# A change to a kernel

A Trainium2 kernel in Tile for eight cores. Each change is traced through the code before it is run; then its result is given, and at the end why.

## The inputs

From the reference program:

~~~python
D_MODEL = 1024
BATCH = 1
SEQ = 512
DEPTH = 2
HEAD_DIM = 64
A_HEADS = 8
A_KV_HEADS = 2
B_GROUPS = ((128, 1), (512, 4), (2048, 16))
B_HEADS_PER_GROUP = 4
B_HEADS = len(B_GROUPS) * B_HEADS_PER_GROUP
GRID_W = 64
ROPE_THETA = 10000.0
Q_BLOCK = 128
N_EXPERTS = 16
N_GROUPS = 4
EXPERTS_PER_GROUP = N_EXPERTS // N_GROUPS
TOP_K = 2
D_EXPERT = 256
LN_EPS = 1e-5
RMS_EPS = 1e-6
DN_ALPHA = (2.0 * DEPTH) ** 0.25
DN_BETA = (8.0 * DEPTH) ** -0.25
A_Q = A_HEADS * HEAD_DIM
A_KV = A_KV_HEADS * HEAD_DIM
B_W = B_HEADS * HEAD_DIM
B_OUT = B_HEADS_PER_GROUP * HEAD_DIM
N_IN = A_Q + 2 * A_KV + 3 * B_W + 2 * D_MODEL
IN_SPLITS = (A_Q, A_Q + A_KV, A_Q + 2 * A_KV, A_Q + 2 * A_KV + B_W,
             A_Q + 2 * A_KV + 2 * B_W, A_Q + 2 * A_KV + 3 * B_W)
kernel_name = "hybrid_gqa_dilated_moe_encoder"
_drawn_inputs = setup_float32
def setup_float32(seed: int = 0) -> dict:
    key = jax.random.key(0)
    ks = jax.random.split(key, 24)
    f32 = jnp.float32
    n = lambda k, shape, sc: jax.random.normal(k, shape, f32) * sc
    d = D_MODEL
    return {
        "x": n(ks[0], (BATCH, SEQ, d), 1.0),
        "c": n(ks[1], (BATCH, d), 1.0),
        "w_ada": n(ks[2], (DEPTH, d, 6 * d), 0.5 * d ** -0.5),
        "b_ada": n(ks[3], (DEPTH, 6 * d), 0.02),
        "w_in": n(ks[4], (DEPTH, d, N_IN), d ** -0.5),
        "q_norm_g": 1.0 + n(ks[5], (DEPTH, HEAD_DIM), 0.02),
        "k_norm_g": 1.0 + n(ks[6], (DEPTH, HEAD_DIM), 0.02),
        "w_branch_a": n(ks[7], (DEPTH, A_Q, d), A_Q ** -0.5),
        "w_branch_b": n(ks[8], (DEPTH, B_OUT, d), B_OUT ** -0.5),
        "w_out": n(ks[9], (DEPTH, d, d), DN_BETA * d ** -0.5),
        "ln1_g": 1.0 + n(ks[10], (DEPTH, d), 0.02),
        "ln1_b": n(ks[11], (DEPTH, d), 0.02),
        "w_router": n(ks[12], (d, N_EXPERTS), d ** -0.5),
        "router_bias": n(ks[13], (N_EXPERTS,), 0.01),
        "w_exp_gate": n(ks[14], (DEPTH, N_EXPERTS, d, D_EXPERT), d ** -0.5),
        "w_exp_up": n(ks[15], (DEPTH, N_EXPERTS, d, D_EXPERT), d ** -0.5),
        "w_exp_down": n(ks[16], (DEPTH, N_EXPERTS, D_EXPERT, d), DN_BETA * D_EXPERT ** -0.5),
        "ln2_g": 1.0 + n(ks[17], (DEPTH, d), 0.02),
        "ln2_b": n(ks[18], (DEPTH, d), 0.02),
    }
def setup_float32(seed=0):
    import zlib
    import numpy as np
    out = dict(_drawn_inputs(seed))
    spreads = {}
    factors = {'b_ada': 4.042, 'q_norm_g': 25.739, 'k_norm_g': 25.245, 'router_bias': 3.338}
    for name, (base, spread) in spreads.items():
        noise = np.random.default_rng([zlib.crc32(name.encode()), seed]).standard_normal(out[name].shape)
        drawn = base * np.exp(spread * noise) if base else spread * noise
        out[name] = __import__('jax').numpy.asarray(drawn.astype(out[name].dtype))
    for name, factor in factors.items():
        out[name] = (out[name] * factor).astype(out[name].dtype)
    return out
def setup_inputs():
    return {k: jnp.asarray(v).astype(jnp.bfloat16) for k, v in setup_float32(0).items()}
~~~

## The kernel

This version passes the check below. Parts that the changes do not touch are left out, as marked.

~~~python
import numpy as np
import ml_dtypes
import concourse.bass as bass
from concourse import mybir
BF = mybir.dt.bfloat16
F32 = mybir.dt.float32
ALU = mybir.AluOpType
ACTF = mybir.ActivationFunctionType
AX = mybir.AxisListType
G = [list(range(8))]
ALPHA = float((2.0 * 2) ** 0.25)
LN_EPS = 1e-5
RMS_EPS = 1e-6
def input_shard_spec():
    return {}
def _consts():
    bf = ml_dtypes.bfloat16
    ident = np.eye(128, dtype=np.float32).astype(bf)
    r = np.arange(4)[None, :]
    m = np.arange(128)[:, None]
    t = 4 * m + r
    row = (t // 64).astype(np.float32)
    col = (t % 64).astype(np.float32)
    inv = (10000.0 ** (-np.arange(0, 32, 2, dtype=np.float32) / 32)).astype(np.float32)
    ang = np.concatenate([row[..., None] * inv, col[..., None] * inv], -1)
    cos = np.repeat(np.cos(ang), 2, axis=-1)
    sin = np.repeat(np.sin(ang), 2, axis=-1)
    sgn = np.tile(np.array([-1.0, 1.0], np.float32), 32)
    sin = sin * sgn
    rope = np.stack([cos, sin], 1)
    rope = rope.astype(np.float32)
    BIG = 1e30
# ... lines 33 to 54 left out
    sel = sel.astype(bf)
    return ident, rope, dtab, sl, sel
def kernel(tc, ins, outs):
    nc = tc.nc
# ... lines 59 to 67 left out
    V, S, P_, T, SY = nc.vector, nc.scalar, nc.gpsimd, nc.tensor, nc.sync
    import contextlib
    with contextlib.ExitStack() as es:
        cp = es.enter_context(tc.sbuf_pool(name="const", bufs=1))
# ... lines 72 to 74 left out
        def psA(dt=F32, shape=(128, 512)):
            return pp.tile(list(shape), dt, tag="psA", bufs=4, name="psA")
        def psB(dt=F32, shape=(128, 512)):
            return pp.tile(list(shape), dt, tag="psB", bufs=4, name="psB")
        DEP = mybir.DependencyInfo(mybir.DependencyClass.Sync, mybir.DependencyReason.DATA)
        def after(dmas, inst):
            for x in dmas:
                tc.add_manual_dep(x.ins, inst.ins.name, DEP, reason="load order")
        vec0 = cp.tile([104, 128], BF, name="vec0")
        vec1 = cp.tile([64, 128], BF, name="vec1")
        ident = cp.tile([128, 128], BF, name="ident")
        S.dma_start(out=vec0[0:8, :], in_=ins["c"][0].rearrange("(k p) -> k p", p=128))
        S.dma_start(out=ident[:], in_=ident_d[:, :])
        S.dma_start(out=vec0[8:104, :], in_=ins["b_ada"][:, :].rearrange("l (k p) -> (l k) p", p=128))
        xo = ap.tile([64, 1024], BF, tag="xo", bufs=1, name="xo")
        SY.dma_start(out=xo[:], in_=ins["x"][0].rearrange("(h i r) d -> h r i d", h=2, r=4)
                     [bass.ds(pid % 2, 1), bass.ds(pid // 2, 1)].rearrange("a b i d -> (a b i) d"))
        wa0 = ap.tile([128, 8, 256], BF, tag="actt", bufs=1, name="wa0")
        w_ada = ins["w_ada"]
        SY.dma_start(out=wa0[:], in_=w_ada[0][:, bass.ds(pid * 256, 256)].rearrange("(k p) n -> p k n", p=128))
        gqk = cp.tile([128, 2, 2, 64], BF, name="gqk")
        def small_loads():
            r = []
            for l in range(2):
                for i, nm in enumerate(["q_norm_g", "k_norm_g"]):
                    r.append(S.dma_start(out=gqk[:, l, i, :], in_=ins[nm][l].unsqueeze(0).to_broadcast([128, 64])))
            for i, nm in enumerate(["ln1_g", "ln2_g", "ln1_b", "ln2_b"]):
                r.append(S.dma_start(out=vec1[16 * i:16 * i + 16, :], in_=ins[nm][:, :].rearrange("l (k p) -> (l k) p", p=128)))
            return r
        w_in = ins["w_in"]
        W = [dict(), dict()]
        def qkv_tiles(l):
            d = W[l]
            d["tok"] = wp.tile([128, 8, 384], BF, tag="wtok", bufs=1, name="wtok")
            d["ft"] = wp.tile([128, 8, 384], BF, tag="wft", bufs=1, name="wft")
        def load_slices(l, which, cols):
            src = w_in[l].rearrange("(k p) n -> p k n", p=128)
            r = []
            for o, c in cols:
                r.append(SY.dma_start(out=W[l][which][:, :, o:o + 64], in_=src[:, :, bass.ds(c, 64)]))
            return r
        j_, kv_ = pid % 4, pid // 4
        def load_ft(l, sl=slice(0, 6)):
            return load_slices(l, "ft", [(256, j_ * 64 + 1536), (320, j_ * 64 + 1792), (0, j_ * 64 + 768),
                                         (64, j_ * 64 + 1024), (128, j_ * 64 + 1280), (192, j_ * 64 + 2048)][sl])
        def load_tok(l):
            return load_slices(l, "tok", [(0, pid * 64), (64, kv_ * 64 + 512), (128, kv_ * 64 + 640), (192, j_ * 64 + 2304)])
        def load_v(l):
            return load_slices(l, "tok", [(256, j_ * 64 + 2560), (320, j_ * 64 + 2816)])
        def load_gate(l):
            d = W[l]
            d["gt"] = wp.tile([128, 8, 256], BF, tag="wgt", bufs=1, name="wgt")
            src = w_in[l].rearrange("(k p) n -> p k n", p=128)
            return [SY.dma_start(out=d["gt"][:, :, 128 * i:128 * i + 128], in_=src[:, :, bass.ds(pid * 128 + (3072 + 1024 * i), 128)])
                    for i in range(2)]
        def load_out(l):
            d = W[l]
            d["pa"] = wp.tile([128, 4, 1024], BF, tag="wpa", bufs=1, name="wpa")
            d["pb"] = wp.tile([128, 4, 1024], BF, tag="wpb", bufs=1, name="wpb")
            d["wo"] = wp.tile([128, 8, 1024], BF, tag="wo", bufs=1, name="wo")
            r = [SY.dma_start(out=d["pa"][:], in_=ins["w_branch_a"][l].rearrange("(p q) n -> p q n", q=4))]
            for h in range(2):
                r.append(SY.dma_start(out=d["pb"][64 * h:64 * h + 64], in_=ins["w_branch_b"][l].rearrange("(p q) n -> p q n", q=4)))
            wsrc = ins["w_out"][l].rearrange("(k p) n -> p k n", p=128)
            for h in range(4):
                r.append(SY.dma_start(out=d["wo"][:, :, 256 * h:256 * h + 256], in_=wsrc[:, :, 256 * h:256 * h + 256]))
            return r
        def load_moe(l):
            d = W[l]
            d["wg"] = wp.tile([128, 2, 8, 256], BF, tag="wg", bufs=1, name="wg")
            d["wu"] = wp.tile([128, 2, 8, 256], BF, tag="wu", bufs=1, name="wu")
            d["wd"] = wp.tile([128, 2, 2, 1024], BF, tag="wd", bufs=1, name="wd")
            r = []
            for e in range(2):
                for nm, key in (("w_exp_gate", "wg"), ("w_exp_up", "wu")):
                    r.append(SY.dma_start(out=d[key][:, e], in_=ins[nm][l][bass.ds(pid * 2 + e, 1)].rearrange("a (k p) n -> p (a k) n", p=128)))
            for e in range(2):
                r.append(SY.dma_start(out=d["wd"][:, e], in_=ins["w_exp_down"][l][bass.ds(pid * 2 + e, 1)].rearrange("a (k p) n -> p (a k) n", p=128)))
            return r
        qkv_tiles(0)
        rope = ap.tile([128, 2, 4, 64], F32, tag="ys", bufs=3, name="rope")
        dtab = ap.tile([128, 2, 768], BF, tag="Sb", bufs=2, name="dtab")
        slp = cp.tile([128, 3], F32, name="slp")
        wr = cp.tile([128, 8, 16], BF, name="wr")
        rb = cp.tile([64, 16], BF, name="rb")
        sel = cp.tile([16, 256], BF, name="sel")
        load_tok(0)
        early, late = load_ft(0, slice(0, 2)), []
        late.append(SY.dma_start(out=rope[:], in_=rope_d[:, :, :, :]))
        late += load_ft(0, slice(2, 6))
        late += load_v(0)
        late.append(SY.dma_start(out=slp[:], in_=sl_d[:, :, :][bass.ds(pid, 1)].rearrange("a p n -> p (a n)")))
        late.append(SY.dma_start(out=dtab[:], in_=dtab_d[:, :, :, :][bass.ds(pid // 4, 1)].rearrange("a p r n -> p (a r) n")))
        late += load_gate(0)
        wa1 = wp.tile([128, 8, 512], BF, tag="wg", bufs=1, name="wa1")
        late.append(SY.dma_start(out=wa1[:], in_=w_ada[0][:, bass.ds(pid * 512 + 2048, 512)].rearrange("(k p) n -> p k n", p=128)))
        lo = load_out(0)
        late += lo[:5]
        later = lo[5:]
        later.append(SY.dma_start(out=sel[:], in_=sel_d[:, :, :][bass.ds(pid, 1)].rearrange("a p n -> p (a n)")))
        later.append(SY.dma_start(out=wr[:], in_=ins["w_router"][:, :].rearrange("(k p) n -> p k n", p=128)))
        later.append(SY.dma_start(out=rb[:], in_=ins["router_bias"][:].unsqueeze(0).to_broadcast([64, 16])))
        onesm = cp.tile([128, 128], BF, name="onesm")
        V.memset(onesm[:], 1.0 / 1024)
        mhalf = cp.tile([128, 64], F32, name="mhalf")
        P_.memset(mhalf[:], -0.5)
        ct = cp.tile([8, 128], F32, name="ct")
        cth = cp.tile([8, 128], F32, name="cth")
        S.activation(cth[:], vec0[0:8, :], ACTF.Tanh, scale=0.5)
        P_.tensor_scalar(ct[:], cth[:], 0.5, 0.5, op0=ALU.mult, op1=ALU.add)
        P_.tensor_tensor(vec0[0:8, :], ct[:], vec0[0:8, :], op=ALU.mult)
        pv0 = psB(BF, (128, 104))
        T.transpose(pv0[:], vec0[:], ident[0:104, 0:104])
        vT0 = cp.tile([128, 104], BF, name="vT0")
        S.copy(vT0[:], pv0[:])
        mod = cp.tile([128, 2, 48], F32, name="mod")
        def mod_part(wt, ncol, dst, bias, name, defer=False):
            pm = psB(F32, (128, ncol))
            for c in range(ncol):
                for k in range(8):
                    T.matmul(pm[:, c:c + 1], lhsT=wt[:, k, c * 128:(c + 1) * 128], rhs=vT0[:, k:k + 1], start=(k == 0), stop=(k == 7))
            ms = cp.tile([128, ncol], F32, name="ms" + name)
            msi = V.tensor_copy(ms[:], pm[:])
            if name == "a":
                after(early, msi)
            mr = cp.tile([128, 8, ncol], F32, name="mr" + name)
            with tc.collective(replica_groups=G, shared_outs=[mr[:]], sems=1) as cc:
                inc = cc.remote_dma_broadcast_einops(mr[:], ms[:], remote_sem=cc.sems[0], repeat="R p f -> S p R f")
                cc.wait_inc(cc.sems[0], inc, acquire=[mr[:]])
            fin = lambda: V.tensor_tensor(dst, mr[:].rearrange("p r n -> p (r n)"), bias, op=ALU.add)
            return fin if defer else fin()
        bst = cp.tile([64, 2, 6], F32, name="bst")
        for i in range(2):
            V.bn_stats(bst[:, i, :], xo[:, 512 * i:512 * i + 512])
        bag = cp.tile([64, 4], F32, name="bag")
        V.bn_aggr(bag[:, 0:2], bst[:])
        P_.tensor_scalar(bag[:, 2:3], bag[:, 1:2], LN_EPS, None, op0=ALU.add)
        P_.tensor_tensor(bag[:, 3:4], bag[:, 2:3], mhalf[0:64, 0:1], op=ALU.pow)
        xn = ap.tile([64, 1024], BF, tag="tG", bufs=1, name="xn")
        xni = V.tensor_scalar(xn[:], xo[:], bag[:, 0:1], bag[:, 3:4], op0=ALU.subtract, op1=ALU.mult)
        mod_part(wa0, 2, mod[:, 0, 0:16], vT0[:, 8:24], "a")
        sc1p = cp.tile([128, 2, 2, 8], F32, name="sc1p")
        V.tensor_scalar(sc1p[:, 0, 0, :], mod[:, 0, 8:16], 1.0, None, op0=ALU.add)
        pxn, pxm = psA(BF, (128, 5, 64)), psA(BF, (128, 3, 64))
        for k in range(8):
            T.transpose(pxn[:, k, :] if k < 5 else pxm[:, k - 5, :], xn[:, k * 128:(k + 1) * 128], ident[0:64, 0:64])
        xT = ap.tile([128, 8, 64], F32, tag="xT", bufs=1, name="xT")
        def bk(v):
            return v.unsqueeze(2).to_broadcast([128, 8, 64])
        def bt(v):
            return v.unsqueeze(1).to_broadcast([128, 8, 64])
        NS = {}
        def ln_setup():
            pv1 = psB(BF, (128, 64))
            T.transpose(pv1[:], vec1[:], ident[0:64, 0:64])
            lnv = cp.tile([128, 4, 2, 8], F32, name="lnv")
            S.activation(lnv[:], pv1[:].rearrange("p (a l k) -> p a l k", a=4, l=2), ACTF.Copy)
            lv = lnv[:].rearrange("p (c w) l k -> p c (w l) k", c=2)
            g, b = lv[:, 0], lv[:, 1]
            pr = cp.tile([128, 2, 4, 8], BF, name="pr")
            P_.tensor_copy(pr[:, 0], b)
            P_.tensor_copy(pr[:, 1], g)
            svs = cp.tile([128, 4, 8, 6], BF, name="svs")
            P_.memset(svs[:], 1.0 / 1024)
            P_.tensor_scalar(svs[:, :, :, 1], pr[:, 1], 1.0 / 1024, None, op0=ALU.mult)
            ag = cp.tile([128, 2, 4, 8], F32, name="ag")
            P_.tensor_scalar(ag[:, 0], g, ALPHA, None, op0=ALU.mult)
            P_.tensor_scalar(ag[:, 1], b, ALPHA, None, op0=ALU.mult)
            yield
            p0 = psB(F32, (128, 64))
            T.matmul(p0[:], lhsT=onesm[:], rhs=pr[:].rearrange("p a n k -> p (a n k)"), start=True, stop=True)
            scl = cp.tile([128, 5, 4], F32, name="scl")
            V.reduce_sum(scl[:, 0:2, :].rearrange("p a n -> p (a n)"), p0[:].rearrange("p (a k) -> p a k", k=8), axis=AX.X)
            bc = cp.tile([128, 4, 8], F32, name="bc")
            P_.tensor_tensor(bc[:], b, scl[:, 0, :].unsqueeze(2).to_broadcast([128, 4, 8]), op=ALU.subtract)
            pq = cp.tile([128, 3, 4, 8], BF, name="pq")
            P_.tensor_tensor(pq[:, 0], g, g, op=ALU.mult)
            P_.tensor_tensor(pq[:, 1], g, bc[:], op=ALU.mult)
            P_.tensor_tensor(pq[:, 2], bc[:], bc[:], op=ALU.mult)
            yield
            p1 = psB(F32, (128, 96))
            T.matmul(p1[:], lhsT=onesm[:], rhs=pq[:].rearrange("p a n k -> p (a n k)"), start=True, stop=True)
            V.reduce_sum(scl[:, 2:5, :].rearrange("p a n -> p (a n)"), p1[:].rearrange("p (a k) -> p a k", k=8), axis=AX.X)
            nsc = cp.tile([128, 5, 4], F32, name="nsc")
            P_.tensor_scalar(nsc[:], scl[:], -1.0, None, op0=ALU.mult)
            P_.tensor_scalar(svs[:, :, :, 2], pq[:, 0], 2.0 / 1024, None, op0=ALU.mult)
            P_.tensor_scalar(svs[:, :, :, 3], pq[:, 1], 2.0 / 1024, None, op0=ALU.mult)
            P_.tensor_scalar(svs[:, :, :, 5], pq[:, 0], 1.0 / 1024, None, op0=ALU.mult)
            n2 = cp.tile([128, 4], F32, name="n2")
            P_.tensor_scalar(n2[:], scl[:, 3, :], -2.0, None, op0=ALU.mult)
            NS.update(scl=scl, nsc=nsc, n2=n2, svs=svs, ag=ag, g=g, b=b, bc=bc)
        def row_consts(G_, B_, S_, sh, name):
            Vx = cp.tile([128, 8, 14], BF, name="Vx" + name)
            V.memset(Vx[:], 0.0)
            for j, v in enumerate((G_, B_, S_)):
                if v is None:
                    continue
                V.tensor_copy(Vx[:, :, j], v)
                V.tensor_tensor(Vx[:, :, 4 + j], v, Vx[:, :, j], op=ALU.subtract)
            V.tensor_copy(Vx[:, :, 8:11], Vx[:, :, 0:3])
            V.tensor_copy(Vx[:, :, 12], sh)
            V.tensor_tensor(Vx[:, :, 13], sh, Vx[:, :, 12], op=ALU.subtract)
            pt = psB(BF, (14, 8, 128))
            for k in range(8):
                T.transpose(pt[:, k, :], Vx[:, k, :], ident[:])
            rc = ap.tile([14, 8, 128], BF, tag="rc", bufs=4, name="rc")
            S.activation(rc[:], pt[:], ACTF.Copy)
            return rc
        def ln_consts(which, l, lm, wm):
            n = 2 * which + l
            nm = "%d" % n
            g, b = NS["g"][:, n], NS["b"][:, n]
            if lm is None:
                return g, row_consts(g, None, None, b, nm), None, None
            o = 0 if wm == 0 else 24
            Sv, sh = sc1p[:, lm, wm, :], mod[:, lm, o:o + 8]
            Gv = cp.tile([128, 2, 8], F32, name="Gv" + nm)
            V.tensor_tensor(Gv[:, 0], g, Sv, op=ALU.mult)
            V.tensor_tensor(Gv[:, 1], NS["bc"][:, n], Sv, op=ALU.mult)
            rh = row_consts(Gv[:, 0], Gv[:, 1], Sv, sh, nm + "h")
            return Gv[:, 0], rh, NS["ag"][:, 0, n], lambda: row_consts(NS["ag"][:, 0, n], None, None, NS["ag"][:, 1, n], nm + "x")
        def affine(Q, sc, tG, rc, out, split, dep=None):
            cf = ap.tile([64, 16], BF, tag="cf", bufs=2, name="cf")
            cq = ap.tile([64, 4], F32, tag="cq", bufs=2, name="cq")
            V.memset(cf[:, 12:14], 1.0)
            i0 = V.tensor_scalar(cf[:, 0:8].rearrange("p (a q) -> p a q", q=4), Q.unsqueeze(1).to_broadcast([64, 2, 4]), sc, None, op0=ALU.mult)
            i1 = V.tensor_scalar(cq[:], Q, sc, None, op0=ALU.mult)
            if dep is not None:
                after([i0, i1], dep)
            V.tensor_tensor(cf[:, 8:12], cq[:], cf[:, 0:4], op=ALU.subtract)
            pr_ = psB(BF, (14, 64))
            T.transpose(pr_[:], cf[:, 0:14], ident[0:64, 0:64])
            pR = psB(F32, (128, 64))
            T.matmul(pR[:], lhsT=cf[:, 3:4].to_broadcast([64, 128]), rhs=ident[0:64, 0:64], start=True, stop=False)
            T.matmul(pR[:], lhsT=cf[:, 11:12].to_broadcast([64, 128]), rhs=ident[0:64, 0:64], start=False, stop=True)
            rows = ap.tile([14, 64], BF, tag="rows", bufs=2, name="rows")
            ri = S.activation(rows[:], pr_[:], ACTF.Copy)
            if split:
                after([S.preload_act_table_set("exp_and_others")], ri)
            yield
            pc = [psA(F32, (128, 4, 64)) for _ in range(2)]
            for k in range(8):
                T.matmul(pc[k // 4][:, k % 4, :], lhsT=rc[:, k, :], rhs=rows[:], start=True, stop=True)
            for i in range(2):
                hs_ = slice(4 * i, 4 * i + 4)
                V.tensor_tensor(tG[:, hs_], tG[:, hs_], pR[:].unsqueeze(1).to_broadcast([128, 4, 64]), op=ALU.mult)
                last = V.tensor_tensor(out[:, hs_], tG[:, hs_], pc[i][:], op=ALU.add)
            yield pc, last
        def ln_chain(emit_pair, xa, gvec, which, l, cst):
            n = 2 * which + l
            Gc, rh, Gx, rx = cst
            t = ap.tile([128, 8, 64], F32, tag="Sb", bufs=2, name="tt")
            st = ap.tile([128, 8, 2, 64], BF, tag="st", bufs=1, name="st")
            tG = ap.tile([128, 8, 64], F32, tag="tG", bufs=1, name="tG")
            ps = psB(F32, (64, 8))
            sv = NS["svs"]
            groups = [(0, 1), (2, 3), (4, 5), (6, 7)] if which == 0 else [(0, 1), (2, 3), (4, 5), (6,), (7,)]
            def stats(ks):
                for k in ks:
                    T.matmul(ps[:, 0:4], lhsT=st[:, k, 0, :], rhs=sv[:, n, k, 0:4], start=(k == 0), stop=(k == 7))
            def stats2():
                for k in range(8):
                    T.matmul(ps[:, 4:6], lhsT=st[:, k, 1, :], rhs=sv[:, n, k, 4:6], start=(k == 0), stop=(k == 7))
            for j, ks in enumerate(groups):
                px = emit_pair(j)
                sl2 = slice(ks[0], ks[-1] + 1)
                for i, k in enumerate(ks):
                    V.scalar_tensor_tensor(t[:, k, :], px[:, i, :], gvec[:, k:k + 1], xa[:, k, :], op0=ALU.mult, op1=ALU.add)
                if which == 0 and j < 3:
                    S.activation(st[:, sl2, 0, :], t[:, sl2, :], ACTF.Copy)
                else:
                    V.tensor_copy(st[:, sl2, 0, :], t[:, sl2, :])
                S.activation(st[:, sl2, 1, :], t[:, sl2, :], ACTF.Square)
                P_.tensor_tensor(tG[:, sl2, :], t[:, sl2, :], Gc[:, sl2].unsqueeze(2).to_broadcast([128, len(ks), 64]), op=ALU.mult)
                if j >= 1:
                    stats(groups[j - 1])
            stats(groups[-1])
            stats2()
            sm = ap.tile([64, 24], F32, tag="sm", bufs=2, name="sm")
            c = lambda i: sm[:, i:i + 1]
            S6 = ap.tile([64, 8], F32, tag="s6", bufs=2, name="s6")
# ... lines 356 to 358 left out
            Q = sm[:, 12:16]
            V.scalar_tensor_tensor(nvar, mu, mu, q, op0=ALU.mult, op1=ALU.subtract)
            S.activation(sd, nvar, ACTF.Sqrt, scale=-1.0, bias=epsc[0:64, :])
            if rx is None:
                V.tensor_scalar(Q[:, 0:1], mu, -1.0, None, op0=ALU.mult)
# ... lines 364 to 366 left out
                hhi = ap.tile([128, 8, 64], BF, tag="hs", bufs=2, name="hs")
                list(affine(Q, r, tG, rh, hhi, False))
                return hhi
            scl, nsc, n2 = NS["scl"], NS["nsc"], NS["n2"]
            V.scalar_tensor_tensor(A, mu, nsc[0:64, 1, n:n + 1], gt, op0=ALU.mult, op1=ALU.add)
            V.scalar_tensor_tensor(u0, mu, scl[0:64, 2, n:n + 1], H2, op0=ALU.mult, op1=ALU.subtract)
            V.scalar_tensor_tensor(C1, mu, n2[0:64, n:n + 1], I2, op0=ALU.mult, op1=ALU.add)
            V.scalar_tensor_tensor(C2, u0, mu, F, op0=ALU.mult, op1=ALU.add)
            V.scalar_tensor_tensor(w, A, A, C2, op0=ALU.mult, op1=ALU.subtract)
            V.memset(Q[:, 1:2], 1.0)
            V.reciprocal(r, sd)
            V.tensor_scalar(m2, w, r, C1, op0=ALU.mult, op1=ALU.subtract)
            V.tensor_scalar(nv2, m2, r, scl[0:64, 4, n:n + 1], op0=ALU.mult, op1=ALU.subtract)
            S.activation(sd2, nv2, ACTF.Sqrt, scale=-1.0, bias=epsc[0:64, :])
            V.scalar_tensor_tensor(Q[:, 0:1], mu, -1.0, r, op0=ALU.mult, op1=ALU.mult)
            V.scalar_tensor_tensor(Q[:, 2:3], A, -1.0, r, op0=ALU.mult, op1=ALU.mult)
            V.tensor_copy(Q[:, 3:4], r)
            V.reciprocal(r2, sd2)
            hhi = ap.tile([128, 8, 64], BF, tag="hs", bufs=2, name="hs")
            _, (pc, hin) = affine(Q, r2, tG, rh, hhi, False)
            xn = ap.tile([128, 8, 64], F32, tag="xT", bufs=1, name="xT")
            Qx = sm[:, 16:20]
            def next_x():
                i0 = P_.tensor_tensor(t[:], t[:], bk(Gx), op=ALU.mult)
                after([i0], hin)
                V.memset(Qx, 0.0)
                V.tensor_scalar(Qx[:, 0:1], mu, -1.0, None, op0=ALU.mult)
                V.memset(Qx[:, 3:4], 1.0)
                yield from affine(Qx, r, t, rx(), xn, True, dep=hin)
            return hhi, tG, pc, hin, xn, next_x
        def gather_h(hhi):
            dst = ap.tile([128, 8, 8, 64], BF, tag="hT", bufs=1, name="hT")
            with tc.collective(replica_groups=G, shared_outs=[dst[:]], sems=2) as cc:
                inc = [cc.remote_dma_broadcast_einops(dst[:, 4 * i:4 * i + 4], hhi[:, 4 * i:4 * i + 4], remote_sem=cc.sems[i], repeat="R p k t -> S p k R t")
                       for i in range(2)]
                for i in range(2):
                    cc.wait_inc(cc.sems[i], inc[i], acquire=[dst[:, 4 * i:4 * i + 4]])
            return dst
        bias = cp.tile([128, 2, 768], F32, name="bias")
        ropel = cp.tile([128, 2, 2, 4, 2, 64], F32, name="ropel")
        def make_rope(eng, l, dep):
            r = []
            for i in range(2):
                gv = gqk[:, l, i, :]
                r.append(eng.tensor_tensor(ropel[:, l, 0, :, i, :], rope[:, 0, :, :], gv.unsqueeze(1).to_broadcast([128, 4, 64]), op=ALU.mult))
                for par in range(2):
                    r.append(eng.tensor_tensor(ropel[:, l, 1, :, i, par::2], rope[:, 1, :, par::2],
                                      gv[:, 1 - par::2].unsqueeze(1).to_broadcast([128, 4, 32]), op=ALU.mult))
            after(r, dep)
        def make_bias(eng, i):
            return [eng.tensor_scalar(bias[:, i, a:b], dtab[:, i, a:b], slp[:, g:g + 1], None, op0=ALU.mult)
                    for g, (a, b) in enumerate(((0, 512), (512, 640), (640, 768)))]
        epsc = cp.tile([128, 1], F32, name="epsc")
        V.memset(epsc[:], LN_EPS)
        sendT = ap.tile([128, 512], BF, name="sendT")
        V.memset(sendT[:], 0.0)
        CST = {}
        for l in range(2):
            d = W[l]
            if l == 0:
                hown_t = ap.tile([128, 8, 64], BF, tag="hs", bufs=2, name="hs")
                for k in range(5, 8):
                    mod_i = S.activation(hown_t[:, k, :], pxm[:, k - 5, :], ACTF.Identity, scale=sc1p[:, 0, 0, k:k + 1], bias=mod[:, 0, k:k + 1])
                hm = ap.tile([128, 8, 64], F32, tag="h2", bufs=1, name="hm")
                V.tensor_tensor(hm[:, 0:5, :], pxn[:], sc1p[:, 0, 0, 0:5].unsqueeze(2).to_broadcast([128, 5, 64]), op=ALU.mult)
                hin = V.tensor_tensor(hown_t[:, 0:5, :], hm[:, 0:5, :], mod[:, 0, 0:5].unsqueeze(2).to_broadcast([128, 5, 64]), op=ALU.add)
                after(small_loads(), mod_i)
                hT = gather_h(hown_t)
                px = psB(BF, (128, 8, 64))
                for k in range(8):
                    T.transpose(px[:, k, :], xo[:, k * 128:(k + 1) * 128], ident[0:64, 0:64])
                xti = V.tensor_scalar(xT[:], px[:], ALPHA, None, op0=ALU.mult)
                after([xti], hin)
# ... lines 440 to 445 left out
            hw = ap.tile([128, 8, 256], BF, tag="hw", bufs=1, name="hw")
# ... lines 447 to 452 left out
            q0 = ap.tile([64, 256], BF, tag="q0", bufs=1, name="q0")
            q1 = ap.tile([64, 256], BF, tag="q1", bufs=1, name="q1")
            q2 = ap.tile([64, 256], BF, tag="q2", bufs=1, name="q2")
            k2 = ap.tile([64, 256], BF, tag="k2", bufs=1, name="k2")
            k0 = ap.tile([64, 512], BF, tag="k0", bufs=1, name="k0")
            k1 = ap.tile([64, 256], BF, tag="k1", bufs=1, name="k1")
            qk_sb = ap.tile([128, 4, 128], BF, tag="qk_sb", bufs=1, name="qk_sb")
            vtok = ap.tile([128, 4, 128], BF, tag="vtok", bufs=1, name="vtok")
            v12 = ap.tile([128, 2, 128], BF, tag="v12", bufs=1, name="v12")
            gs = ap.tile([128, 8, 2, 64], BF, tag="gs", bufs=1, name="gs")
            gr = ap.tile([128, 8, 2, 64], BF, tag="gr", bufs=1, name="gr")
            def tok_mm(hf):
                pA = psA(F32, (128, 2, 256))
                for i in range(2):
                    r = 2 * hf + i
                    for k in range(8):
                        T.matmul(pA[:, i, :], lhsT=hTf[:, k, r * 128:(r + 1) * 128], rhs=tok[:, k, 0:256], start=(k == 0), stop=(k == 7))
                return pA
            def rope_half(hf, pA):
                sq = ap.tile([128, 2, 128], F32, tag="sq", bufs=2, name="sq")
                S.activation(sq[:], pA[:, :, 0:128], ACTF.Square)
                S.activation(vtok[:, 2 * hf:2 * hf + 2, :], pA[:, :, 128:256], ACTF.Copy)
                ss = ap.tile([128, 4], F32, tag="ss", bufs=2, name="ss")
                V.reduce_sum(ss[:], sq[:].rearrange("p i (q e) -> p (i q) e", e=64), axis=AX.X)
                rs = ap.tile([128, 4], F32, tag="rs", bufs=2, name="rs")
                P_.tensor_scalar(ss[:], ss[:], 64 * RMS_EPS, None, op0=ALU.add)
                pw = P_.tensor_tensor(rs[:], ss[:], mhalf[:, 0:4], op=ALU.pow)
                t1 = ap.tile([128, 2, 128], F32, tag="t1", bufs=2, name="t1")
                t2 = ap.tile([128, 2, 128], F32, tag="t2", bufs=2, name="t2")
                C = ropel[:, l, 0, 2 * hf:2 * hf + 2].rearrange("p i q e -> p i (q e)")
# ... lines 483 to 487 left out
                V.tensor_tensor(qk_sb[:, 2 * hf:2 * hf + 2, :].rearrange("p i (q e) -> p (i q) e", e=64),
                                t1[:].rearrange("p i (q e) -> p (i q) e", e=64),
                                rs[:].unsqueeze(2).to_broadcast([128, 4, 64]), op=ALU.mult)
                return pw
            pgs = {}
            def gate_mm():
                for i in range(2):
                    pgs[i] = psA()
                    for k in range(8):
                        T.matmul(pgs[i][:], lhsT=d["gt"][:, k, i * 128:(i + 1) * 128], rhs=hTf[:, k, :], start=(k == 0), stop=(k == 7))
                        yield
            def gate_act(i):
                tg = ap.tile([128, 512], F32, tag="tg", bufs=2, name="tg")
                S.activation(tg[:], pgs[i][:], ACTF.Tanh, scale=0.5)
                P_.tensor_scalar(gs[:, :, i, :], tg[:].rearrange("p (s t) -> p s t", t=64), 0.5, 0.5, op0=ALU.mult, op1=ALU.add)
            def b_scores(i):
                s0 = psB()
                T.matmul(s0[:], lhsT=q0[:, i * 128:(i + 1) * 128], rhs=k0[:], start=True, stop=True)
                s1 = psB(F32, (128, 256))
                T.matmul(s1[:, 0:128], lhsT=q1[:, i * 128:(i + 1) * 128], rhs=k1[:, i * 128:(i + 1) * 128], start=True, stop=True)
                T.matmul(s1[:, 128:256], lhsT=q2[:, i * 128:(i + 1) * 128], rhs=k2[:, i * 128:(i + 1) * 128], start=True, stop=True)
                return s0, s1
            def b_max(i, s):
                Sb = ap.tile([128, 768], F32, tag="Sb", bufs=2, name="Sb")
                mx = ap.tile([128, 4], F32, tag="mx", bufs=2, name="mx")
                for n, (src, a, b) in enumerate(((s[0][:], 0, 512), (s[1][:], 512, 768))):
                    V.tensor_tensor_reduce(Sb[:, a:b], src, bias[:, i, a:b], 1.0, -3.0e38 if n == 0 else mx[:, n - 1:n], ALU.add, ALU.max, mx[:, n:n + 1])
                V.tensor_scalar(mx[:, 3:4], mx[:, 1:2], -1.0, None, op0=ALU.mult)
                return Sb[:], mx[:, 3:4], 768
            def a_scores(r):
                sc = psB()
                T.matmul(sc[:], lhsT=qT[:, r * 128:(r + 1) * 128], rhs=kT[:], start=True, stop=True)
                return sc
            def a_max(sc):
                nm = ap.tile([128, 1], F32, tag="nm", bufs=4, name="nm")
                V.tensor_reduce(nm[:], sc[:], axis=AX.X, op=ALU.max, negate=True)
                return sc[:], nm[:], 512
            def exp_(m):
                src, nm, n = m
                Pm = ap.tile([128, 768], BF, tag="Pm", bufs=3, name="Pm")
                sm = ap.tile([128, 2], F32, tag="smx", bufs=4, name="smx")
                S.activation(Pm[:, 0:n], src, ACTF.Exp, bias=nm, accum_out=sm[:, 0:1])
                return Pm, sm
            def diag(e):
                Pm, sm = e
                V.reciprocal(sm[:, 1:2], sm[:, 0:1])
                dg = ap.tile([128, 128], BF, tag="dg", bufs=3, name="dg")
                V.tensor_scalar(dg[:], ident[:], sm[:, 1:2], None, op0=ALU.mult)
                return Pm, dg
            def tr_mm(Pd, b0, n):
                Pm, dg = Pd
                pp_ = psB(F32, (128, 4, 128))
                for b in range(n):
                    T.matmul(pp_[:, b, :], lhsT=Pm[:, (b0 + b) * 128:(b0 + b + 1) * 128], rhs=dg[:], start=True, stop=True)
                return pp_
            def new_pt():
                return ap.tile([128, 6, 128], BF, tag="pt", bufs=3, name="pt")
            def tr_cp(pt, pp_, b0, n, act):
                if act:
                    S.activation(pt[:, b0:b0 + n, :], pp_[:, 0:n, :], ACTF.Copy)
                else:
                    V.tensor_copy(pt[:, b0:b0 + n, :], pp_[:, 0:n, :])
            def pv(pt, nblk, lhs_of, dst):
                for b in range(nblk):
                    T.matmul(dst, lhsT=lhs_of(b), rhs=pt[:, b, :], start=(b == 0), stop=(b == nblk - 1))
            def vb(i):
                return lambda b: vtok[:, b, 64:128] if b < 4 else v12[:, i, (b - 4) * 64:(b - 3) * 64]
            ET = mybir.EngineType
# ... lines 556 to 563 left out
            for k in range(8):
                T.matmul(p3[:], lhsT=ft[:, k, 256:384], rhs=hTf[:, k, :], start=(k == 0), stop=(k == 7))
            S.activation(k0[:], p3[0:64, :], ACTF.Copy)
            V.tensor_copy(k1[:], p3[64:128, bass.ds((pidv // 4) * 256, 256)])
            p1 = psA(F32, (128, 256))
            for k in range(8):
                T.matmul(p1[:], lhsT=ft[:, k, 0:128], rhs=hw[:, k, :], start=(k == 0), stop=(k == 7))
            S.activation(q0[:], p1[0:64, :], ACTF.Copy, scale=0.125)
            V.tensor_scalar(q1[:], p1[64:128, :], 0.125, None, op0=ALU.mult)
            p2 = psA(F32, (128, 256))
            for k in range(8):
                T.matmul(p2[:], lhsT=ft[:, k, 128:256], rhs=hw[:, k, :], start=(k == 0), stop=(k == 7))
            S.activation(q2[:], p2[0:64, :], ACTF.Copy, scale=0.125)
            V.tensor_copy(k2[:], p2[64:128, :])
            if l == 0:
                after(make_bias(P_, 1), pw)
                make_bias(V, 0)
            pV = psA(F32, (128, 2, 128))
# ... lines 582 to 586 left out
            sB0 = b_scores(0)
            S.activation(v12[:], pV[:], ACTF.Copy)
            mB0 = b_max(0, sB0)
            sB1 = b_scores(1)
            pT = psA(BF, (128, 512))
            for r in range(4):
                T.transpose(pT[:, r * 128:(r + 1) * 128], qk_sb[:, r, :], ident[:])
            qT = ap.tile([64, 512], BF, tag="qT", bufs=1, name="qT")
            kT = ap.tile([64, 512], BF, tag="kT", bufs=1, name="kT")
            S.activation(kT[:], pT[64:128, :], ACTF.Copy)
            eB0 = exp_(mB0)
            V.tensor_copy(qT[:], pT[0:64, :])
# ... lines 599 to 610 left out
            dB1 = diag(eB1)
            tr_cp(ptB0, pB0b, 4, 2, True)
            tr_cp(ptB0, pB0a, 0, 4, False)
            mA1 = a_max(sA1)
            fill(1)
            pB1a, pB1b = tr_mm(dB1, 0, 4), tr_mm(dB1, 4, 2)
            tr_cp(ptB1, pB1a, 0, 4, True)
            eA1 = exp_(mA1)
            dA0 = diag(eA0)
            tr_cp(ptB1, pB1b, 4, 2, False)
            oB = psA(F32, (128, 256))
            pv(ptB0, 6, vb(0), oB[64:128, 0:128])
# ... lines 623 to 630 left out
            dA1 = diag(eA1)
            tr_cp(ptA0, pA0_, 0, 4, False)
            pv(ptB1, 6, vb(1), oB[64:128, 128:256])
            sA3 = a_scores(3)
# ... lines 635 to 638 left out
            if l == 0:
                fin_b = mod_part(wa1, 4, mod[:, 0, 16:48], vT0[:, 24:56], "b", defer=True)
            tr_cp(ptA1, pA1_, 0, 4, True)
            eA3 = exp_(mA3)
            dA2 = diag(eA2)
# ... lines 644 to 648 left out
            V.tensor_copy(sendT[64:128, bass.ds((pidv // 4) * 256, 256)], oB[64:128, :])
            tr_cp(ptA2, pA2_, 0, 4, False)
            pv(ptA1, 4, va, oA[:, 128:256])
            gate_act(1)
# ... lines 653 to 655 left out
            pv(ptA2, 4, va, oA[:, 256:384])
            tr_cp(ptA3, pA3_, 0, 4, False)
            pv(ptA3, 4, va, oA[:, 384:512])
            snd = S.activation(sendT[0:64, :], oA[:], ACTF.Copy)
            msched.__exit__(None, None, None)
            rA = ap.tile([128, 4, 64], BF, tag="rA", bufs=1, name="rA")
            rB = ap.tile([128, 4, 64], BF, tag="rB", bufs=1, name="rB")
# ... lines 663 to 680 left out
            mT = ap.tile([128, 8, 64], BF, tag="mT", bufs=1, name="mT")
            m1 = ap.tile([128, 8, 64], F32, tag="Sb", bufs=2, name="m1")
            m2 = ap.tile([128, 8, 64], F32, tag="tG", bufs=1, name="m2")
# ... lines 684 to 689 left out
            for h in range(2):
                hs_ = slice(4 * h, 4 * h + 4)
                V.tensor_tensor(m2[:, hs_], pab[1][h][:], gr[:, hs_, 1, :], op=ALU.mult)
            for q in range(4):
                hs_, hq = slice(2 * q, 2 * q + 2), slice(2 * (q % 2), 2 * (q % 2) + 2)
                m1i = V.tensor_tensor(m1[:, hs_], pab[0][q // 2][:, hq], gr[:, hs_, 0, :], op=ALU.mult)
                if q == 0:
                    after(ldm, m1i)
                V.tensor_tensor(mT[:, hs_], m1[:, hs_], m2[:, hs_], op=ALU.add)
            def wout_pair(j):
                px = psA(F32, (128, 2, 64))
                for i in range(2):
                    dt = 2 * j + i
                    for k in range(8):
                        T.matmul(px[:, i, :], lhsT=d["wo"][:, k, dt * 128:(dt + 1) * 128], rhs=mT[:, k, :], start=(k == 0), stop=(k == 7))
                return px
            hhi, zR, pc, hin2, xT, next_x = ln_chain(wout_pair, xT, mod[:, l, 16:24], 0, l, CST[(0, l)])
            h2T = gather_h(hhi)
            h2 = ap.tile([128, 8, 64], F32, tag="h2", bufs=1, name="h2")
            for i in range(2):
                V.tensor_tensor(h2[:, 4 * i:4 * i + 4], zR[:, 4 * i:4 * i + 4], pc[i][:], op=ALU.add)
            if l == 0:
                wa2 = wp.tile([128, 8, 768], BF, name="wa2")
# ... lines 713 to 717 left out
            hlo = ap.tile([128, 8, 64], BF, tag="hlo", bufs=1, name="hlo")
            P_.tensor_tensor(hlo[:], h2[:], hhi[:], op=ALU.subtract)
            h2f = h2T[:].rearrange("p k r t -> p k (r t)")
            cb = ap.tile([128, 2, 512], BF, tag="cb", bufs=1, name="cb")
            act = ap.tile([128, 2, 2, 512], BF, tag="actt", bufs=1, name="actt")
            msched = tc.manual_schedule(engines={mybir.EngineType.PE})
            msched.__enter__()
            def gate_up(e, f, mid=None):
# ... lines 726 to 731 left out
                th = ap.tile([128, 512], F32, tag="tg", bufs=2, name="tg")
                th_i = S.activation(th[:], pg[:], ACTF.Tanh, scale=0.5)
                sl = ap.tile([128, 512], F32, tag="sl", bufs=2, name="sl")
                V.scalar_tensor_tensor(sl[:], th[:], 1.0, pg[:], op0=ALU.add, op1=ALU.mult)
# ... lines 736 to 739 left out
            def combine(e, ctr):
                pcb = psB()
                T.matmul(pcb[:], lhsT=sel[:, e * 128:(e + 1) * 128], rhs=ctr[:].rearrange("p r t -> p (r t)"), start=True, stop=True)
                S.activation(cb[:, e, :], pcb[:], ACTF.Copy, scale=0.5)
            gate_up(0, 0)
            plg = psB(F32, (64, 16))
            for n, hh in enumerate((hhi, hlo)):
                for k in range(8):
                    T.matmul(plg[:], lhsT=hh[:, k, :], rhs=wr[:, k, :], start=(n == 0 and k == 0), stop=(n == 1 and k == 7))
            rt = ap.tile([64, 12, 16], F32, tag="rt", bufs=1, name="rt")
            sco, selv = rt[:, 0, :], rt[:, 1, :]
            S.activation(rt[:, 2, :], plg[:], ACTF.Exp, scale=-1.0)
            V.tensor_scalar(rt[:, 2, :], rt[:, 2, :], 1.0, None, op0=ALU.add)
            V.reciprocal(sco, rt[:, 2, :])
# ... lines 754 to 765 left out
            gm = rt[:, 5, 0:1]
            V.reduce_max(gm, gr_, axis=AX.X)
            ig = rt[:, 5, 4:8]
            V.tensor_scalar(ig, gr_, gm, None, op0=ALU.is_ge)
            w4 = rt[:, 6, :].rearrange("p (g e) -> p g e", e=4)
            V.tensor_tensor(w4, s4, t2_.unsqueeze(2).to_broadcast([64, 4, 4]), op=ALU.is_ge)
            V.tensor_tensor(w4, w4, ig.unsqueeze(2).to_broadcast([64, 4, 4]), op=ALU.mult)
            V.tensor_tensor(rt[:, 7, :], rt[:, 6, :], sco, op=ALU.mult)
            dn = rt[:, 5, 8:9]
            V.reduce_sum(dn, rt[:, 7, :], axis=AX.X)
            V.reciprocal(rt[:, 5, 9:10], dn)
            cmb = ap.tile([64, 16], BF, tag="cmb", bufs=1, name="cmb")
# ... lines 778 to 784 left out
            def send_ct():
                pct = psB(BF, (16, 64))
                T.transpose(pct[:], cmb[:], ident[0:64, 0:64])
                cts = ap.tile([16, 64], BF, tag="cts", bufs=1, name="cts")
                V.tensor_copy(cts[:], pct[:])
                ctr = box["ctr"] = ap.tile([16, 8, 64], BF, tag="ctr", bufs=1, name="ctr")
                with tc.collective(replica_groups=G, shared_outs=[ctr[:]], sems=1) as cc:
                    inc = cc.remote_dma_broadcast_einops(ctr[:], cts[:], remote_sem=cc.sems[0], repeat="R p t -> S p R t")
                    cc.wait_inc(cc.sems[0], inc, acquire=[ctr[:]])
            th_i = gate_up(1, 0, mid=send_ct)
            if l == 0:
                after(load_ft(1) + load_tok(1) + load_v(1) + load_gate(1), th_i)
                make_rope(P_, 1, th_i)
            def comb2():
                ctr = box["ctr"]
                for e in range(2):
                    combine(e, ctr)
                for e, f in ((0, 0), (0, 1), (1, 0)):
                    V.tensor_tensor(act[:, e, f, :], act[:, e, f, :], cb[:, e, :], op=ALU.mult)
# ... lines 804 to 806 left out
            def down(dt, efs):
                if dt not in pys:
                    pys[dt] = psA()
                for ef in efs:
                    T.matmul(pys[dt][:], lhsT=d["wd"][:, ef // 2, ef % 2, dt * 128:(dt + 1) * 128], rhs=act[:, ef // 2, ef % 2, :], start=(ef == 0), stop=(ef == 3))
# ... lines 812 to 825 left out
            for c in range(4):
                ys = ap.tile([128, 2, 8, 64], BF, tag="ys" if c < 3 else "gs", bufs=3 if c < 3 else 1, name="ys")
                yr = ap.tile([128, 2, 8, 64], BF, tag="yr", bufs=4, name="yr")
# ... lines 829 to 848 left out
            def ysum_pair(j):
                nd = 2 if j < 3 else 1
                pf = psA(F32, (128, nd, 64))
                for R in range(8):
                    T.matmul(pf[:].rearrange("p d t -> p (d t)"), lhsT=ident[:], rhs=fl(yrs, j)[:, R], start=(R == 0), stop=(R == 7))
                return pf
# ... lines 855 to 858 left out
        og = ap.tile([64, 2, 512], BF, tag="xo", bufs=1, name="og")
        oall = wp.tile([64, 2, 8, 512], BF, tag="wo", bufs=1, name="oall")
# ... lines 861 to 875 left out
~~~

## The check

Each version is built for the chip and then run in the instruction-level simulator with its race detector on. The run must end, and the outputs must be finite and agree with the reference within bounds. A version can fail by a data race, a semaphore race, a deadlock, NaN or inf, wrong values, a read of memory that it has not written, or a refusal by the build. The simulator fills memory that was never written with NaN and refuses most reads of bytes that still belong to an earlier tile. Tile gives a tile its slot at its first write; tiles of one tag take their slots in the order in which the code first writes them, while other ready work may be reordered; a deadlock over slots is found when the kernel is built.

## Change 1, to the kernel above

~~~diff
--- before.py
+++ after.py
@@ -264,8 +264,8 @@
             P_.tensor_scalar(n2[:], scl[:, 3, :], -2.0, None, op0=ALU.mult)
             NS.update(scl=scl, nsc=nsc, n2=n2, svs=svs, ag=ag, g=g, b=b, bc=bc)
         def row_consts(G_, B_, S_, sh, name):
-            Vx = cp.tile([128, 8, 14], BF, name="Vx" + name)
-            V.memset(Vx[:], 0.0)
+            Vx = cp.tile([128, 8, 32], BF, name="Vx" + name)
+            P_.memset(Vx[:], 0.0)
             for j, v in enumerate((G_, B_, S_)):
                 if v is None:
                     continue
@@ -274,10 +274,10 @@
             V.tensor_copy(Vx[:, :, 8:11], Vx[:, :, 0:3])
             V.tensor_copy(Vx[:, :, 12], sh)
             V.tensor_tensor(Vx[:, :, 13], sh, Vx[:, :, 12], op=ALU.subtract)
-            pt = psB(BF, (14, 8, 128))
-            for k in range(8):
-                T.transpose(pt[:, k, :], Vx[:, k, :], ident[:])
-            rc = ap.tile([14, 8, 128], BF, tag="rc", bufs=4, name="rc")
+            pt = psB(BF, (128, 2, 128))
+            for a in range(2):
+                T.transpose(pt[:, a, :], Vx[:, 4 * a:4 * a + 4, :].rearrange("p k j -> p (k j)"), ident[:])
+            rc = ap.tile([128, 2, 128], BF, tag="rc", bufs=4, name="rc")
             S.activation(rc[:], pt[:], ACTF.Copy)
             return rc
         def ln_consts(which, l, lm, wm):
@@ -294,27 +294,28 @@
             rh = row_consts(Gv[:, 0], Gv[:, 1], Sv, sh, nm + "h")
             return Gv[:, 0], rh, NS["ag"][:, 0, n], lambda: row_consts(NS["ag"][:, 0, n], None, None, NS["ag"][:, 1, n], nm + "x")
         def affine(Q, sc, tG, rc, out, split, dep=None):
-            cf = ap.tile([64, 16], BF, tag="cf", bufs=2, name="cf")
+            cf = ap.tile([64, 4, 32], BF, tag="cf", bufs=2, name="cf")
             cq = ap.tile([64, 4], F32, tag="cq", bufs=2, name="cq")
-            V.memset(cf[:, 12:14], 1.0)
-            i0 = V.tensor_scalar(cf[:, 0:8].rearrange("p (a q) -> p a q", q=4), Q.unsqueeze(1).to_broadcast([64, 2, 4]), sc, None, op0=ALU.mult)
+            P_.memset(cf[:], 1.0)
+            i0 = V.tensor_scalar(cf[:, :, 0:8].rearrange("p g (a q) -> p g a q", q=4), Q.unsqueeze(1).unsqueeze(1).to_broadcast([64, 4, 2, 4]), sc, None, op0=ALU.mult)
             i1 = V.tensor_scalar(cq[:], Q, sc, None, op0=ALU.mult)
             if dep is not None:
                 after([i0, i1], dep)
-            V.tensor_tensor(cf[:, 8:12], cq[:], cf[:, 0:4], op=ALU.subtract)
-            pr_ = psB(BF, (14, 64))
-            T.transpose(pr_[:], cf[:, 0:14], ident[0:64, 0:64])
+            V.tensor_tensor(cf[:, :, 8:12], cq[:].unsqueeze(1).to_broadcast([64, 4, 4]), cf[:, :, 0:4], op=ALU.subtract)
+            pr_ = psB(BF, (128, 64))
+            T.transpose(pr_[:], cf[:].rearrange("p g j -> p (g j)"), ident[0:64, 0:64])
             pR = psB(F32, (128, 64))
-            T.matmul(pR[:], lhsT=cf[:, 3:4].to_broadcast([64, 128]), rhs=ident[0:64, 0:64], start=True, stop=False)
-            T.matmul(pR[:], lhsT=cf[:, 11:12].to_broadcast([64, 128]), rhs=ident[0:64, 0:64], start=False, stop=True)
-            rows = ap.tile([14, 64], BF, tag="rows", bufs=2, name="rows")
+            T.matmul(pR[:], lhsT=cf[:, 0, 3:4].to_broadcast([64, 128]), rhs=ident[0:64, 0:64], start=True, stop=False)
+            T.matmul(pR[:], lhsT=cf[:, 0, 11:12].to_broadcast([64, 128]), rhs=ident[0:64, 0:64], start=False, stop=True)
+            rows = ap.tile([128, 64], BF, tag="rows", bufs=2, name="rows")
             ri = S.activation(rows[:], pr_[:], ACTF.Copy)
             if split:
                 after([S.preload_act_table_set("exp_and_others")], ri)
             yield
             pc = [psA(F32, (128, 4, 64)) for _ in range(2)]
             for k in range(8):
-                T.matmul(pc[k // 4][:, k % 4, :], lhsT=rc[:, k, :], rhs=rows[:], start=True, stop=True)
+                bs = slice(32 * (k % 4), 32 * (k % 4) + 14)
+                T.matmul(pc[k // 4][:, k % 4, :], lhsT=rc[bs, k // 4, :], rhs=rows[bs, :], start=True, stop=True)
             for i in range(2):
                 hs_ = slice(4 * i, 4 * i + 4)
                 V.tensor_tensor(tG[:, hs_], tG[:, hs_], pR[:].unsqueeze(1).to_broadcast([128, 4, 64]), op=ALU.mult)
~~~

### Trace

1. The hunks in order.
   - `row_consts`, first part: `Vx` goes from [128, 8, 14] to [128, 8, 32], and its memset moves from `V` to `P_`.
   - `row_consts`, second part: eight transposes into `psB(BF, (14, 8, 128))` become two into `psB(BF, (128, 2, 128))`. `rc` (tag "rc", 4 bufs) becomes [128, 2, 128].
   - `affine`, first part: `cf` (tag "cf", 2 bufs) becomes [64, 4, 32], with a full memset on `P_`. The writes of columns 0:8 and 8:12 are repeated over four blocks.
   - `affine`, second part: `pr_` and `rows` (tag "rows", 2 bufs) get 128 partitions. The `pR` matmuls index block 0.
   - `affine`, third part: the eight `pc` matmuls read `rc[bs, k // 4, :]` and `rows[bs, :]` with `bs` starting at 32·(k % 4).
   - The semaphore, collective and DMA code is untouched.

2. `Vx` contents. Columns 0:3, 4:7, 8:11, 12 and 13 are written per k as before. `V.tensor_copy(Vx[:, :, 8:11], Vx[:, :, 0:3])` and the others reach the same column numbers. When B and S are `None`, their columns come from `P_.memset(Vx[:], 0.0)`, which covers all 8·32 = 256 elements. Is the Pool memset ordered before the Vector writes? Both are tracked accesses of one Tile tile, so the scheduler emits the semaphore for that write-after-write. `P_` writes SBUF here, which is allowed. Columns 14:32 stay zero, so no unwritten bytes reach the transpose.

3. The transposes of `Vx`. For a=0 the input is `Vx[:, 0:4, :]`, contiguous and flattened to [128, 128]. Element (k, j) is column 32k + j, so row 32k + j of `pt[:, 0, :]` holds coefficient j of block k. For a=1, row 32(k−4) + j holds coefficient j of block k. The output is bf16, 128 elements at byte offsets 0 and 256, so every pair is an aligned word, and 512 bytes fit one 2 KiB bank. Do the two transposes disturb each other? Both contract over all 128 partitions, hence use the same full row tile, and TensorE matmuls complete in program order. Neither accumulates. No fault there.

4. `rc` and the index used later. `S.activation(rc[:], pt[:], ACTF.Copy)` copies [128, 2, 128]. The consumer for k=0 reads `rc[0:14, 0, :]`, for k=3 `rc[96:110, 0, :]`, for k=5 `rc[32:46, 1, :]`, for k=7 `rc[96:110, 1, :]`. With step 3 each holds rows 0..13 of block k. The values agree with the old layout `rc[:, k, :]`.

5. `cf`. The memset fills 128 columns with 1.0. `i0` writes `cf[:, :, 0:8]` seen as [64, 4, 2, 4]. Its input is `Q` [64, 4], unsqueezed twice to [64, 1, 1, 4] and broadcast to [64, 4, 2, 4], so the shapes match with three free dimensions. The low part writes [64, 4, 4] from `cq[:].unsqueeze(1).to_broadcast([64, 4, 4])` minus `cf[:, :, 0:4]`. Columns 12:14 stay 1.0, as before, in every block. Columns 14:32 are 1.0 and are never selected by `bs`. Is the memset, now on Pool, a problem with `after([i0, i1], dep)`? The memset carries no manual dependency and reads nothing, so it can only run early, after its slot frees; no cycle is created by it. Closed by `P_.memset(cf[:], 1.0)` having no operand.

6. `pr_`, `rows`, `pR`. `cf` flattened is [64, 128], its transpose is [128, 64] bf16 and 64 columns is an even aligned run. Row 32g + j holds coefficient j for each g. `rows` copies all 128 partitions. `pR` uses `cf[:, 0, 3:4]` and `cf[:, 0, 11:12]`, the same values as the old columns 3 and 11; K is 64 for both, so both accumulate from one row tile.

7. Space. `Vx` grows from 8·14·2 = 224 to 512 bytes per name; with seven names (0h, 0x, 1h, 1x, 2h, 2x, 3) that is 7·288 = 2016 bytes. `rc` shrinks from 8·128·2 = 2048 to 512 bytes, times 4 bufs, a saving of 6144. `cf` grows from 32 to 256 bytes, times 2, so 448. If the two pools are sized by their own tiles, the sum still falls by 3680 bytes.

8. The `pc` matmuls: are the operands legal? For k=1, `lhsT=rc[32:46, 0, :]` is [14, 128] and `rhs=rows[32:46, :]` is [14, 64]. Both start at partition 32, and the output `pc[0][:, 1, :]` is [128, 64] from partition 0. The Trainium skill's TensorE page says a row tile follows from the operands' start partition, which may be 0, 32, 64 or 96. K=14 fits a 32-row tile, so the starts 0, 32, 64, 96 are accepted positions.

9. What does that choice of position do to the writes? Run k=0..3:
   - k=0: rows 0-13, row tile at 0, writes `pc[0][:, 0, :]`, bytes 0-255 of the bank.
   - k=1: row tile at 32, writes bytes 256-511.
   - k=2: row tile at 64, writes bytes 512-767.
   - k=3: row tile at 96, writes bytes 768-1023.
   
   `pc[0]` is `psA(F32, (128, 4, 64))`, 1024 bytes per partition, hence one bank. All four write partitions 0-127, so all four quadrants. k=4..7 repeat this in `pc[1]`. Before the change every one of these read `rows[:]` at partitions 0-13, a single row tile.

10. Does anything order those four? They are adjacent on TensorE in one loop, with no semaphore or other engine's work between them. TensorE's in-order completion might be thought to close it. But the skill's TensorE part on packing describes matmuls on distinct row groups starting about 4 ns apart and running concurrently, against a 64-column stream that takes far longer. In-order start and end does not separate their writes: streams offset by a few ns are both writing in the same cycles. The skill's PSUM page states that different row tiles may not access one PSUM bank at the same time, that software must synchronise them, and that two such writes of one tiling mode into one bank × quadrant raise the collision error (measured at 4 or more fp32 columns per matmul). Here there are 64 columns. Disjoint columns do not help, since the rule is by bank and quadrant.

11. Does Tile insert the missing wait? Its dependency tracking serialises two different engines in a bank; two TensorE instructions get queue order only, which is enough except across row tiles. The remedy it leaves to the author is a separate PSUM tile per row tile, and `pc` has only two tiles for four row tiles each. No printed line closes the suspicion.

12. Remaining places. The Vector reads of `pc[i]` still depend on all its writers. The order of psA and psB allocations is unchanged: one `pt`, one `pr_`, one `pR`, two `pc`. The left-out body of `ln_chain` does not define `pc`. Every caller of `affine` (`list(affine(...))`, `_, (pc, hin) = affine(...)`, `next_x`) runs the loop, so the hazard is met at the first LayerNorm.

13. Weighing. Values, layout, space and slots all close. The one open fault is four unordered TensorE writes from row tiles 0, 32, 64, 96 into one bank, certain at each call of `affine`. The race detector should be expected to report it as a PSUM bank conflict before any output is compared. If it does not model row-tile concurrency, the arithmetic would be right.

Verdict before the run: it fails with a data race (chance of passing: 14 in 100).

### Result

The version failed with a data race.

~~~text
concourse.bass_interp.WorkerRaceCondition: Worker process crashed during simulation: 1 (exit code 1), 2 (exit code 1), 3 (exit code 1), 4 (exit code 1), 5 (exit code 1), 6 (exit code 1), 7 (exit code 1), 8 (exit code 1)
Worker 1 raised bass_rust.PsumBankConflict: PSUM bank conflict (core 0): PE WRITE(psA_929) and the earlier PE WRITE(psA_929) both use PSUM bank 7, partitions 0-31, and nothing orders them: the earlier instruction is PE instruction #756 and engine PE is only synchronized with PE instructions through #746. PSUM collision: two Tensor Engine matmuls from different row tiles (stationary operands at SBUF partitions 0 and 32, tiling mode 32x128) write the same PSUM bank quadrant (partitions 0-127 and 0-127) without ordering. The PE array runs different row tiles of one tiling mode concurrently; on tr [cut]
Prior Instruction I-931 :  PE Matmult wait:S[Activation_88]>=38 out=[dt.float32@psA_929_set:[[256, 128], [1, 64]]] in=[dt.bfloat16@rows_927_set:[[64, 14], [1, 64]], dt.bfloat16@rc_705_set:[[256, 14], [1, 128]]] start_tensor_calc=True stop_tensor_calc=True tile_size=(32, 128) tile_position=(0, 0) ldweights=False  layer=timed_kernel
Current Instruction I-932 :  PE Matmult out=[dt.float32@psA_929_set+64:[[256, 128], [1, 64]]] in=[dt.bfloat16@rows_927_set+2048:[[64, 14], [1, 64]], dt.bfloat16@rc_705_set+8192:[[256, 14], [1, 128]]] start_tensor_calc=True stop_tensor_calc=True tile_size=(32, 128) tile_position=(32, 0) ldweights=False  layer=timed_kernel
Prior Instruction Traceback:
File "kernel.py", line 707, in kernel
hhi, zR, pc, hin2, xT, next_x = ln_chain(wout_pair, xT, mod[:, l, 16:24], 0, l, CST[(0, l)])
File "kernel.py", line 387, in ln_chain
_, (pc, hin) = affine(Q, r2, tG, rh, hhi, False)
File "kernel.py", line 318, in affine
T.matmul(pc[k // 4][:, k % 4,
~~~

## Trying a fix

Steps 9 and 10 already found it: `psA_929` is `pc[0]`. I-931 is k=0 (`tile_position=(0, 0)`), I-932 is k=1 (+64 columns, `tile_position=(32, 0)`), both in bank 7. The message is cut after "on tr". A repair must give each `pc` bank one row tile; zero-padded K=128 does so without extra psA slots.

~~~diff
--- before.py
+++ after.py
@@ -308,6 +308,9 @@
             T.matmul(pR[:], lhsT=cf[:, 0, 3:4].to_broadcast([64, 128]), rhs=ident[0:64, 0:64], start=True, stop=False)
             T.matmul(pR[:], lhsT=cf[:, 0, 11:12].to_broadcast([64, 128]), rhs=ident[0:64, 0:64], start=False, stop=True)
-            rows = ap.tile([128, 64], BF, tag="rows", bufs=2, name="rows")
-            ri = S.activation(rows[:], pr_[:], ACTF.Copy)
+            rows = ap.tile([128, 4, 64], BF, tag="rows", bufs=2, name="rows")
+            P_.memset(rows[:], 0.0)
+            for g_ in range(4):
+                gp = slice(32 * g_, 32 * g_ + 32)
+                ri = S.activation(rows[gp, g_, :], pr_[gp, :], ACTF.Copy)
             if split:
                 after([S.preload_act_table_set("exp_and_others")], ri)
@@ -315,6 +318,5 @@
             pc = [psA(F32, (128, 4, 64)) for _ in range(2)]
             for k in range(8):
-                bs = slice(32 * (k % 4), 32 * (k % 4) + 14)
-                T.matmul(pc[k // 4][:, k % 4, :], lhsT=rc[bs, k // 4, :], rhs=rows[bs, :], start=True, stop=True)
+                T.matmul(pc[k // 4][:, k % 4, :], lhsT=rc[:, k // 4, :], rhs=rows[:, k % 4, :], start=True, stop=True)
             for i in range(2):
                 hs_ = slice(4 * i, 4 * i + 4)
~~~

All eight `pc` matmuls now contract over 128 partitions, so no two row tiles meet in a bank. Each `rows[:, g, :]` is zero outside block g, and `Vx` columns 14:32 are zero, so only the 14 wanted products remain. `rows` grows by 384 bytes in each of 2 bufs, 768 in all, below step 7's saving of 3680. The new risks are the Pool memset's order, which Tile tracks, and a fault after the first LayerNorm that the stop hid. Chance of passing: 87 in 100.

The patched version passed the check.

The patch cures the fault: each `pc` bank is now written from one full row tile. The "must" in "A repair must give each `pc` bank one row tile" is too strict: a wait that orders the matmuls of different row tiles would also meet the rule. The two `Vx` transposes stay. Given up are the 14-row matmuls on separate row groups and the single copy into `rows`, now a memset and four copies. The pass covers the hunks together, and the patched version was not run on a chip. The printed code shows no other place to mend.

## Why change 1 failed

The deciding rule is on the Trainium skill's PSUM page: different row tiles may not access one bank at the same time, so software must order them, and disjoint columns do not excuse it. Tile gives two TensorE instructions queue order only. Before the change, operands at partitions 0-13 kept all eight matmuls in one row tile.

A chip would meet the fault too: the page records error 1004 for such pairs at 4 or more fp32 columns.

The trace in hindsight. Steps 9 to 11 decided it. The result settles step 13's doubt: the detector does model row-tile concurrency. The patched version's pass bears out the values and layout of steps 2 to 6, which the failed run had stopped before comparing.

Step 12 is false in "the hazard is met at the first LayerNorm". The first one normalises `xo` with `V.bn_stats` and never calls `affine`; the traceback shows the first report in `ln_chain` under `wout_pair`.

Step 12's "left-out body of `ln_chain` does not define `pc`" is a guess, and step 7's seven `Vx` names rest on left-out `ln_consts` calls.

To carry over. When a change moves matmul operands to start partitions 32, 64 or 96, list which PSUM bank and quadrants each row tile writes: unsynchronised row tiles of one tiling mode need separate banks or quadrants, even for disjoint columns.
